# A change to a kernel

A Trainium2 kernel in Tile. Each change is traced through the code before it is run; then its result is given, and at the end why.

## The inputs

From the reference program:

~~~python
D_MODEL = 1024
BATCH = 1
SEQ = 512
DEPTH = 2
GRID_W = 64
CTX_LEN = 256
N_MIXERS = 2
N_MLA = (DEPTH + 1) // 2
N_HYENA = DEPTH // 2
MLA_HEADS = 16
QK_NOPE = 64
QK_ROPE = 32
QK_DIM = QK_NOPE + QK_ROPE
V_HEAD = 64
Q_LORA = 512
KV_LORA = 256
ROPE_THETA = 10000.0
Q_BLOCK = 128
HY_BANDS = 16
HY_POS_DIM = 1 + 2 * HY_BANDS
HY_FILTER_HIDDEN = 64
HY_DECAY_SLOW = math.log(100.0) / 1.5
HY_DECAY_FAST = math.log(100.0) / 0.3
HY_FILTER_INIT = 0.02
D_FF = 2816
EPS = 1e-6
F32 = jnp.float32
DEPTH_2 = 1
SSM_WIDTH = D_MODEL // 2
SSM_GROUP_SIZE = 16
SSM_GROUPS = SSM_WIDTH // SSM_GROUP_SIZE
SSM_STATE = 64
DT_MIN = 1e-3
DT_MAX = 1e-1
POOL_WIDTH = D_MODEL // 2
POOL_WINDOWS = (2, 4, 8, 16)
POOL_GROUPS = len(POOL_WINDOWS)
POOL_GROUP = POOL_WIDTH // POOL_GROUPS
N_IN = 2 * SSM_WIDTH + 2 * POOL_WIDTH + 2 * D_MODEL
_drawn_inputs = setup_inputs
def setup_inputs(seed=0):
    out = dict(first_inputs(seed))
    for name, value in second_inputs(seed + 1).items():
        if name != "x":
            out[name + "_2"] = value
    return out
def setup_inputs(seed=0):
    import zlib
    import numpy as np
    out = dict(_drawn_inputs(seed))
    spreads = {}
    factors = {'mla_g_q': 8.0,
     'hy_b_out': 8.0,
     'ffn_conv_b': 2.734,
     'b_in_2': 7.982,
     'ssm_log_dt_2': 45.384,
     'ssm_lam_re_2': 64.0,
     'ssm_lam_im_2': 38.432,
     'ssm_b_re_2': 54.736,
     'ssm_b_im_2': 58.968,
     'ssm_c_re_2': 56.36,
     'ssm_c_im_2': 55.88,
     'ssm_b_glu_2': 54.767}
    for name, (base, spread) in spreads.items():
        noise = np.random.default_rng([zlib.crc32(name.encode()), seed]).standard_normal(out[name].shape)
        drawn = base * np.exp(spread * noise) if base else spread * noise
        out[name] = jnp.asarray(drawn.astype(out[name].dtype))
    for name, factor in factors.items():
        out[name] = (out[name] * factor).astype(out[name].dtype)
    return out
~~~

## The kernel

This version passes the check below. Parts that the changes do not touch are left out, as marked.

~~~python
import math
from contextlib import ExitStack
import numpy as np
import concourse.bass as bass
import concourse.tile as tile
from concourse import mybir
F32 = mybir.dt.float32
F32R = mybir.dt.float32r
AF = mybir.ActivationFunctionType
ALU = mybir.AluOpType
AX = mybir.AxisListType
PSUM = bass.MemoryType.PSUM
DRAM = bass.MemoryType.DRAM
D = 1024
L = 512
LC = 256
KT = 8
# ... lines 18 to 21 left out
QK_SCALE = 1.0 / math.sqrt(96)
# ... lines 23 to 33 left out
for _n, _w in [
    ("nmix", 16), ("nffn", 16), ("gq", 4), ("gkv", 2), ("hbin", 24), ("hcw", 72), ("hcb", 24),
    ("hbout", 8), ("fcw", 264), ("fcb", 88), ("fing", 8), ("ng2", 8), ("bin2", 32), ("ssmd", 4),
    ("bglu", 4), ("pscale", 4), ("fng2", 8), ("modb", 96),
# ... lines 38 to 40 left out
NVEC = _off
def _cols(v):
    return np.asarray(v).reshape(-1, 128).T
def host_inputs(inp):
    f = lambda n: np.asarray(inp[n])
    out = {}
    out["xT"] = f("x")[0].T.reshape(8, 128, 512)
    out["ctxT"] = f("ctx")[0].T.reshape(8, 128, 256)
    out["c2"] = np.stack([_cols(f("c")[0]), _cols(f("c_ctx"))], axis=2).reshape(128, 16)
    out["crow"] = f("c").reshape(1, 1024)
    vecs = {
        "nmix": _cols(f("norm_mix_g")), "nffn": _cols(f("norm_ffn_g")), "gq": _cols(f("mla_g_q")),
        "gkv": _cols(f("mla_g_kv")), "hbin": _cols(f("hy_b_in")), "hcw": _cols(f("hy_conv_w")),
# ... lines 54 to 56 left out
        "pscale": _cols(f("pool_scale_2")), "fng2": _cols(f("final_norm_g_2")), "modb": _cols(f("mod_b")),
    }
    out["vecs"] = np.concatenate([vecs[n] for n in VEC], axis=1)
    def blocks(w, kt):
        k, n = w.shape
        nm = n // 128
        a = w.reshape(kt, 128, nm, 128).transpose(2, 0, 1, 3).reshape(nm * kt, 128, 128)
# ... lines 64 to 70 stand in the diff
    rot = np.concatenate([np.arange(8, 16), np.arange(0, 8), np.arange(24, 32), np.arange(16, 24)])
    pe = wdkv[:, 256:]
    out["wdkv"] = blocks(np.concatenate([wdkv[:, :256], pe[:, rot], pe[:, rot], pe, pe], axis=1), 8)
    wuq = f("mla_w_uq")[0].reshape(512, 16, 96)
    wuq = np.concatenate([wuq, wuq[:, :, 64:][:, :, rot]], axis=2).reshape(512, 2048)
    out["wuq"] = blocks(wuq, 4)
    out["wuk"] = blocks(f("mla_w_uk")[0], 2)
    out["wuv"] = f("mla_w_uv")[0].reshape(2, 128, 4, 256).transpose(2, 1, 0, 3).reshape(4, 128, 512)
# ... lines 79 to 82 left out
    for l in range(2):
        b = blocks(wup[l], 8).reshape(2, 22, 128, 1024).transpose(1, 0, 2, 3)
        up.append(b.reshape(44, 128, 1024))
        for hf in range(2):
            dn.append(blocks(wdn[l][hf * 1408:(hf + 1) * 1408], 11))
# ... lines 88 to 90 left out
    for q, e in enumerate(((), (0,), (1, 2), (3, 4, 5, 6, 7))):
        order += [16 + 2 * q, 8 + 2 * q, 17 + 2 * q, 9 + 2 * q] + list(e)
    out["hyin"] = blocks(f("hy_w_in")[0], 8)[order]
    out["hyout"] = blocks(f("hy_w_out")[0], 8)
    out["fw1"] = f("hy_f_w1")[0]
    out["fw2"] = f("hy_f_w2")[0]
    out["fw3"] = f("hy_f_w3")[0]
    out["fvec"] = np.stack([f("hy_f_b1")[0], f("hy_f_freq1")[0], f("hy_f_b2")[0], f("hy_f_freq2")[0]], axis=1)
    out["decay"] = f("hy_decay")
    out["dbias"] = f("hy_d_bias")
# ... lines 101 to 115 left out
    def hc(a):
# ... lines 117 to 121 left out
def constants():
# ... lines 123 to 134 left out
    qtab = np.concatenate([np.ones((64, L)), cos, sin], axis=0) * QK_SCALE
    ktab = np.concatenate([sin, sin, cos, cos], axis=0)
# ... lines 137 to 142 left out
    out["zT"] = z.T.astype(np.float32)
    out["negt"] = (-t).reshape(128, 4).astype(np.float32)
# ... lines 145 to 149 left out
    fw = np.stack([c, s, -c, -s], axis=0).transpose(3, 0, 2, 1).reshape(128, 4, 4, 128)
    fw = np.concatenate([fw[:, 0], fw[:, 1], fw[:, 2, 2:], fw[:, 3, 2:]], axis=1).reshape(128, 1536)
    iv = (np.stack([c, s], axis=0) / 512.0).transpose(1, 0, 2, 3).reshape(128, 1024)
    out["fwt"] = fw.astype(np.float32)
    out["ivt"] = iv.astype(np.float32)
    out["ident"] = np.eye(128, dtype=np.float32)
    rc = []
    for win in (2, 4, 8, 16):
        rc.append(1.0 / np.minimum(pos + 1, win))
    out["rcnt"] = np.concatenate(rc).astype(np.float32).reshape(1, 2048)
    return out
def build(nc, tc, A, dbg=None):
    dbg = dbg or {}
    es = ExitStack()
    pe, act, dve = nc.tensor, nc.scalar, nc.vector
    def dump(name, ap):
        if name in dbg:
            nc.sync.dma_start(out=dbg[name], in_=ap)
    const = es.enter_context(tc.tile_pool(name="const", bufs=1))
    wp = es.enter_context(tc.tile_pool(name="wp", bufs=4))
    dram = es.enter_context(tc.tile_pool(name="dram", bufs=1, space=DRAM))
    vecs = const.tile([128, NVEC], F32, name="vecs")
    ident = const.tile([128, 128], F32, name="ident")
    ones = const.tile([128, 128], F32, name="ones")
    epst = const.tile([128, 1], F32, name="epst")
    mods = const.tile([128, 96], F32, name="mods")
# ... lines 176 to 183 stand in the diff
        o = VEC[name][0] + i
        return vecs[:, o:o + n]
    def low(n):
        return tc.high_priority(offset=-n)
    def opool(es_, name, bufs, **kw):
        if "space" not in kw:
            kw["reuse_waits"] = "tile"
        return es_.enter_context(tc.tile_pool(name=name, bufs=bufs, **kw))
    class Stream:
        def __init__(self, src, name, width=1024, ahead=1):
            self.src, self.name, self.blk, self.w, self.ahead = src, name, {}, width, ahead
        def load(self, b):
            if b in self.blk or b >= self.src.shape[0]:
                return
            w = self.w
            raw = wp.tile([128, w], F32, name=f"r_{self.name}_{b}", tag="raw")
            nc.sync.dma_start(out=raw, in_=self.src[b])
            hi = wp.tile([128, w], F32R, name=f"h_{self.name}_{b}", tag="whi")
            lo = wp.tile([128, w], F32R, name=f"l_{self.name}_{b}", tag="wlo")
            act.activation(hi, raw, AF.Copy)
            dve.tensor_tensor(out=lo, in0=raw, in1=hi.bitcast(F32), op=ALU.subtract)
            self.blk[b] = (hi, lo)
        def block(self, b):
            for i in range(self.ahead + 1):
                self.load(b + i)
            return self.blk[b]
        def unit(self, u):
            hi, lo = self.block(u // 8)
            o = (u % 8) * 128
            return hi[:, o:o + 128], lo[:, o:o + 128]
    def split(dsthi, dstlo, src):
        act.activation(dsthi, src, AF.Copy)
        dve.tensor_tensor(out=dstlo, in0=src, in1=dsthi.bitcast(F32), op=ALU.subtract)
    def mm3(ps, w, a, start, stop):
        pe.matmul(ps, w[0], a[0], start=start, stop=False)
        pe.matmul(ps, w[0], a[1], start=False, stop=False)
        pe.matmul(ps, w[1], a[0], start=False, stop=stop)
    def chunk(ps, ws, u0, acts, sl):
        n = len(acts)
        for k in range(n):
            mm3(ps, ws.unit(u0 + k), (acts[k][0][:, sl], acts[k][1][:, sl]), k == 0, k == n - 1)
    FULL = slice(0, L)
    HALVES = (slice(0, 256), slice(256, 512))
    def lead(pss, ws, u0s, acts):
        n = len(acts)
        for sl in HALVES:
            for k in range(n):
                for ps, u0 in zip(pss, u0s):
                    mm3(ps[:, sl], ws.unit(u0 + k), (acts[k][0][:, sl], acts[k][1][:, sl]), k == 0, k == n - 1)
    def stats(pp, tp, tiles, dim):
        w = tiles[0].shape[-1]
        accs = None
        for k, t in enumerate(tiles):
            sq = tp.tile([128, 256], F32, name=f"sq{k}", tag="sq", bufs=2)[:, :w]
            act.activation(sq, t, AF.Square)
            if accs is None:
                accs = sq
            else:
                a2 = tp.tile([128, 256], F32, name=f"sa{k}", tag="sa", bufs=2)[:, :w]
                dve.tensor_tensor(out=a2, in0=accs, in1=sq, op=ALU.add)
                accs = a2
        ps = pp.tile([128, L], F32, name="ps_st", tag="mm")
        pe.matmul(ps[:, :w], ones, accs, start=True, stop=True)
        sd = tp.tile([128, 256], F32, name="sd", tag="sd", bufs=1)[:, :w]
        act.activation(sd, ps[:, :w], AF.Sqrt, bias=epst, scale=1.0 / dim)
        rs = tp.tile([128, 256], F32, name="rs", tag="rs", bufs=3)[:, :w]
        dve.reciprocal(out=rs, in_=sd)
        return rs
    def affine(tp, t, rs, g, sh, hi, lo):
        w = t.shape[-1]
        y = tp.tile([128, 256], F32, name="ny", tag="ny", bufs=4)[:, :w]
        dve.scalar_tensor_tensor(out=y, in0=t, scalar=g, in1=rs, op0=ALU.mult, op1=ALU.mult)
        if sh is None:
            act.activation(hi, y, AF.Copy)
            dve.tensor_tensor(out=lo, in0=y, in1=hi.bitcast(F32), op=ALU.subtract)
        else:
            act.activation(hi, y, AF.Identity, bias=sh)
            dve.scalar_tensor_tensor(out=lo, in0=y, scalar=sh, in1=hi.bitcast(F32), op0=ALU.add, op1=ALU.subtract)
    def pair_tiles(pool, name, n, w=L, tag=None):
        his = [pool.tile([128, w], F32R, name=f"{name}h{k}", tag=tag or f"{name}h{k}") for k in range(n)]
        los = [pool.tile([128, w], F32R, name=f"{name}l{k}", tag=tag or f"{name}l{k}") for k in range(n)]
        return his, los
    def residual_gemm(pp, ws, acts, evac, u_of=lambda m: m * 8, klead=2, nhalf=2, nxt=None, after=None):
# ... lines 267 to 281 left out
        for i, sl in enumerate(HALVES):
            for m in range(KT - nhalf, KT):
                ps = pp.tile([128, L], F32, name="ps_r", tag="mm")
                chunk(ps[:, :256], ws, u_of(m), acts, sl)
                evac(m, sl, ps[:, :256])
            if after is not None:
                after(sl)
    def M(l, part, k=0, n=8):
        o = l * 48 + part * 8 + k
        return mods[:, o:o + n]
    gM0, gC0, gF0, gM1, gF1, gb1 = [moda[:, 8 * i:8 * i + 8] for i in range(6)]
    shc = moda[:, 48:56]
    def gain(dst, sc, g):
        dve.scalar_tensor_tensor(out=dst, in0=sc, scalar=1.0, in1=g, op0=ALU.add, op1=ALU.mult)
    def mod_row(mpool, cb, n):
        raw = mpool.tile([128, 1024], F32, name="mr", tag="mr", bufs=2)
        nc.sync.dma_start(out=raw, in_=A["modT"][n - 16])
        dve.tensor_tensor_reduce(raw, raw, cb, 1.0, 0.0, ALU.mult, ALU.add, mods[:, n:n + 1])
    def mod_bias(n0, n1):
        dve.tensor_tensor(out=mods[:, n0:n1], in0=mods[:, n0:n1], in1=V("modb", n0, n1 - n0), op=ALU.add)
    def load_cb(mpool):
        cb = mpool.tile([128, 1024], F32, name="cb")
        nc.sync.dma_start(out=cb, in_=A["crow"].broadcast_to([128, 1024]))
        act.activation(cb, cb, AF.Silu)
        return cb
    sc2 = const.tile([128, 16], F32, name="sc2")
    act.activation(sc2, c2, AF.Silu)
    es_a = ExitStack()
    rp = opool(es_a, "rp", 1, side="right")
    tp = opool(es_a, "tp0", 2, side="right")
    x0 = [rp.tile([128, L], F32, name=f"x0_{k}") for k in range(KT)]
    cts = [rp.tile([128, LC], F32, name=f"ct{k}") for k in range(KT)]
    def again(k, name):
        return rp.tile([128, L], F32, name=name, tag=f"x0_{k}")
    def againc(k, name):
# ... lines 317 to 330 stand in the diff
            dve.tensor_scalar(out=n, in0=a, scalar1=1.0 / TWO_PI, scalar2=0.25, op0=ALU.mult, op1=ALU.add)
            dve.tensor_scalar(out=n, in0=n, scalar1=MAGIC, scalar2=None, op0=ALU.add)
        else:
            dve.tensor_scalar(out=n, in0=a, scalar1=1.0 / TWO_PI, scalar2=MAGIC, op0=ALU.mult, op1=ALU.add)
        dve.tensor_scalar(out=n, in0=n, scalar1=MAGIC, scalar2=None, op0=ALU.subtract)
        r = tp.tile(shape, F32, name="rsr" + tag, tag="rsr" + tag, bufs=1)
        dve.scalar_tensor_tensor(out=r, in0=n, scalar=-C1, in1=a, op0=ALU.mult, op1=ALU.add)
        dve.scalar_tensor_tensor(out=r, in0=n, scalar=-C2, in1=r, op0=ALU.mult, op1=ALU.add)
        dve.scalar_tensor_tensor(out=r, in0=n, scalar=-C3, in1=r, op0=ALU.mult, op1=ALU.add)
        if quarter:
            dve.tensor_scalar(out=r, in0=r, scalar1=math.pi / 2, scalar2=None, op0=ALU.add)
        dve.tensor_scalar(out=r, in0=r, scalar1=PI32, scalar2=-PI32, op0=ALU.min, op1=ALU.max)
# ... lines 343 to 349 stand in the diff
            pe.matmul(ps[:64], wgt, src, start=True, stop=True)
            a = tp.tile([64, L], F32, name="fa", bufs=1)
            dve.tensor_scalar(out=a, in0=ps[:64], scalar1=fv[:, 2 * i:2 * i + 1], scalar2=fv[:, 2 * i + 1:2 * i + 2],
                              op0=ALU.add, op1=ALU.mult)
# ... lines 354 to 366 stand in the diff
            ps = pp.tile([128, L], F32, name="psr", tag="mm")
            pe.matmul(ps[0:1], src[:, 0:1], fw3[:, cs], start=True, stop=True)
            dve.tensor_tensor(out=db[:, cs], in0=ps[0:1], in1=db[:, cs], op=ALU.add)
        w3a = hp.tile([64, 1024], F32, name="w3a")
        dve.tensor_tensor(out=w3a, in0=fw3[:, :1024], in1=fw3[:, 1024:], op=ALU.add)
        dve.tensor_tensor(out=fw3[:, :1024], in0=fw3[:, :1024], in1=fw3[:, 1024:], op=ALU.subtract)
        w3 = (w3a, fw3)
# ... lines 374 to 381 stand in the diff
                w = tp.tile([128, W], F32, name="win", bufs=4)
                act.activation(w, dec, AF.Exp, scale=t["nt"][:, r:r + 1])
                win.append(w)
            for ab in range(2):
                th, tl = [], []
                for r in range(4):
                    ps = pp.tile([128, L], F32, name="psh", tag="mm")
                    pe.matmul(ps[:, :W], src[:, r::4], w3[ab][:, cs], start=True, stop=True)
                    a = tp.tile([128, W], F32, name="ta")
                    dve.tensor_tensor(out=a, in0=ps[:, :W], in1=win[r], op=ALU.mult)
                    if r == 0:
                        dve.tensor_copy(a[0:1, :], db[:, cs])
                    h_ = tp.tile([128, W], F32R, name="tah", bufs=5)
                    l_ = tp.tile([128, W], F32R, name="tal", bufs=5)
# ... lines 396 to 401 stand in the diff
                m = ab
                s = 1 - ab
                for q, (ta, tb), ops in (
                    (0, ([(4 * m, 0), (4 * m + 2, 2)], [(4 * m + 1, 1), (4 * m + 3, 3)]), (ALU.add, ALU.subtract)),
                    (2, ([(4 * m, 0), (8 + 2 * m, 2)], [(4 * s + 1, 1), (9 + 2 * s, 3)]),
                     (ALU.add, ALU.subtract) if ab == 0 else (ALU.subtract, ALU.add)),
                ):
                    ps = pp.tile([128, 2, W], F32, name="pac", tag="mm")
                    acc(ps[:, 0], ta)
                    acc(ps[:, 1], tb)
                    sb = tp.tile([128, W], F32, name="sb")
                    act.activation(sb, ps[:, 1], AF.Copy)
                    for e in range(2):
# ... lines 415 to 526 stand in the diff
    ph.close()
    es_a.close()
    es_o = ExitStack()
    op_ = opool(es_o, "op", 1, side="right")
# ... lines 531 to 536 stand in the diff
    wuv = Stream(A["wuv"], "wuv", width=512, ahead=0)
    vt, Qt, Pt, Tt, Ot = {}, {}, {}, {}, {}
    def proj_v(qr, j):
        uvh, uvl = wuv.block(qr)
        ps = pp.tile([128, L], F32, name="psv", tag="pj")
        js = slice(j * 128, (j + 1) * 128)
        for k in range(2):
            w = slice(k * 256, (k + 1) * 256)
            pe.matmul(ps[:, :256], ckh[k][:, js], uvh[:, w], start=(k == 0), stop=False)
            pe.matmul(ps[:, :256], ckl[k][:, js], uvh[:, w], start=False, stop=False)
            pe.matmul(ps[:, :256], ckh[k][:, js], uvl[:, w], start=False, stop=(k == 1))
        v = ap_.tile([128, 4, 2, 64], F32R, name="v", bufs=12)
        p3 = ps[:, :256].rearrange("p (h d) -> p h d", h=4)
        act.activation(v[:, :, 0, :], p3, AF.Copy)
        dve.tensor_tensor(out=v[:, :, 1, :], in0=p3, in1=v[:, :, 0, :].bitcast(F32), op=ALU.subtract)
        vt[qr, j] = v
    def proj_k(h, part):
        cs = (slice(0, L), KC)[part]
        w_ = cs.stop - cs.start
        psk = pp.tile([128, L], F32, name="psk", tag="pj")
        for k in range(2):
            mm3(psk[:, :w_], wuk.unit(h + k), (ckh[k][:, cs], ckl[k][:, cs]), k == 0, k == 1)
        for e in range(2):
            b = (h + e) % 3
            act.activation(Kh[b][0:64, cs], psk[64 * e:64 * e + 64, :w_], AF.Copy)
            dve.tensor_tensor(out=Kl[b][0:64, cs], in0=psk[64 * e:64 * e + 64, :w_],
                              in1=Kh[b][0:64, cs].bitcast(F32), op=ALU.subtract)
    def proj_q(h):
        psq = pp.tile([128, L], F32, name="psq", tag="pj")
        chunk(psq, wuq, h * 4, cq, FULL)
        qf = ap_.tile([128, L], F32, name="qf", bufs=1)
        dve.tensor_tensor(out=qf, in0=psq, in1=qtab, op=ALU.mult)
        Qh = ap_.tile([128, L], F32R, name="Qh")
        Ql = ap_.tile([128, L], F32R, name="Ql")
        split(Qh, Ql, qf)
        Qt[h] = (Qh, Ql)
    def score(h, i):
        kb = h % 3
        Qh, Ql = Qt[h]
        qs = slice(i * 128, (i + 1) * 128)
        pss = pp.tile([128, 1024], F32, name="pss", tag="sc", bufs=2)
        for ks in (slice(0, L), KC):
# ... lines 579 to 581 left out
        nm = ap_.tile([128, 1], F32, name="nm", bufs=4)
        dve.tensor_reduce(out=nm, in_=pss[:, :NK], axis=AX.X, op=ALU.max, negate=True)
        p = ap_.tile([128, NK], F32, name="p", bufs=8)
        sm = ap_.tile([128, 1], F32, name="sm", bufs=4)
# ... lines 586 to 595 stand in the diff
        for i in range(4):
            pe.transpose(pst[:, i * 128:(i + 1) * 128], Pt[h, i][:, j * 128:(j + 1) * 128], ident)
        pth = ap_.tile([128, L], F32R, name="pth", bufs=4)
        ptl = ap_.tile([128, L], F32R, name="ptl", bufs=4)
        split(pth, ptl, pst)
        Tt[h, j] = (pth, ptl)
    def pv_(h, j):
# ... lines 603 to 606 left out
        pe.matmul(Ot[h], vw, pth, start=(j == 0), stop=False)
        pe.matmul(Ot[h], vw, ptl, start=False, stop=(j == 5))
        if j == 5:
            pso = Ot.pop(h)
# ... lines 611 to 625 stand in the diff
        vq = (h + 2) // 4 if (h % 4 >= 2 and h + 2 < H) else None
        steps = [
            (score, n1, (h + 1, 0)), (proj_q, n2, (h + 2,)), (trans, True, (h, 0)),
            (proj_k, kk, (h + 2, 0)), (trans, True, (h, 1)), (pv_, True, (h, 0)),
            (score, n1, (h + 1, 1)), (trans, True, (h, 2)), (pv_, True, (h, 1)), (trans, True, (h, 3)),
            (proj_v, vq is not None, (vq, 3 * (h % 2))), (pv_, True, (h, 2)),
            (score, n1, (h + 1, 2)), (trans, True, (h, 4)), (pv_, True, (h, 3)),
            (proj_k, kk, (h + 2, 1)), (trans, True, (h, 5)),
# ... lines 634 to 642 stand in the diff
    xp = opool(es, "xp", 1)
    xs = [xp.tile([128, L], F32, name=f"x{k}") for k in range(KT)]
    for k in range(KT):
        nc.sync.dma_start(out=xs[k], in_=A["xT"][k])
    H_ = opool(es, "H", 1)
    tp = opool(es, "tp", 2)
    pp = opool(es, "pp", 6, space=PSUM)
    def tmp(name, dt_=F32, shape=(128, L)):
        return tp.tile(list(shape), dt_, name=name, tag="tmp", bufs=8)
    ph = ExitStack()
    hp = opool(ph, "hpo", 1)
# ... lines 654 to 663 stand in the diff
            dve.scalar_tensor_tensor(out=xs[m][:, sl], in0=ps, scalar=g[:, m:m + 1], in1=xs[m][:, sl],
                                     op0=ALU.mult, op1=ALU.add)
        return ev
    def norm_after(g, sh, his, los):
        def after(sl):
            rs = stats(pp, tp, [t[:, sl] for t in xs], D)
            for k in range(KT):
                affine(tp, xs[k][:, sl], rs, g[:, k:k + 1], sh[:, k:k + 1], his[k][:, sl], los[k][:, sl])
        return after
    up = Stream(A["wup"][0], "up0")
    hh, hl = pair_tiles(H_, "h", KT)
    residual_gemm(pp, Stream(A["wo"], "wo"), list(zip(oh, ol)), resid(M(0, 2)), nxt=up,
                  after=norm_after(gF0, M(0, 3), hh, hl))
    dump("x1", xs[3])
    ph.close()
    es_o.close()
    def conv3(ps, o, w0, w1, w2, b):
        act.activation(o, ps, AF.Identity, scale=w1, bias=b)
        dve.scalar_tensor_tensor(out=o[:, 1:L], in0=ps[:, 0:L - 1], scalar=w0, in1=o[:, 1:L], op0=ALU.mult, op1=ALU.add)
        dve.scalar_tensor_tensor(out=o[:, 0:L - 1], in0=ps[:, 1:L], scalar=w2, in1=o[:, 0:L - 1], op0=ALU.mult, op1=ALU.add)
    def ffn(l, ws, hh, hl, after, nxt, bg):
        ph = ExitStack()
        hp = opool(ph, f"hpf{l}", 1)
        gen = bg(ph)
        hx = list(zip(hh, hl))
        def step(n):
            with low(60):
                for _ in range(n):
                    next(gen, None)
        def fcw(tap, ch):
            return V("fcw", l * 132 + tap * 44 + ch)
        first = [None]
        def pair(p):
            if p == 0:
                psa, psg, first[0] = [pp.tile([128, L], F32, name="psl", tag="mm") for _ in range(3)]
                lead([psa, psg, first[0]], ws, [0, 8, 16], hx)
            else:
                if p == 1:
                    psa = first[0]
                else:
                    psa = pp.tile([128, L], F32, name="psa", tag="mm")
                    chunk(psa, ws, p * 16, hx, FULL)
                psg = pp.tile([128, L], F32, name="psg", tag="mm")
                chunk(psg, ws, p * 16 + 8, hx, FULL)
            oa, og = tmp("oa"), tmp("og")
            for ps, o, ch in ((psa, oa, p), (psg, og, 22 + p)):
                conv3(ps, o, fcw(0, ch), fcw(1, ch), fcw(2, ch), V("fcb", l * 44 + ch))
            act.activation(og, og, AF.Silu)
            dve.tensor_tensor(out=oa, in0=oa, in1=og, op=ALU.mult)
            mh = hp.tile([128, L], F32R, name=f"mh{p}", tag="mh", bufs=12)
# ... lines 714 to 720 stand in the diff
            residual_gemm(pp, wd, ms, resid(M(l, 5)), u_of=lambda m: m * 11, **kw)
        ms = [pair(p) for p in range(12)]
        down(0, ms[:11], nhalf=0)
        ms = ms[11:] + [pair(p) for p in range(12, 22)]
        step(1000)
        down(1, ms, nxt=nxt, after=after)
        ph.close()
# ... lines 728 to 735 stand in the diff
        gain(gF1, M(1, 4), V("nffn", 8, 8))
        dve.tensor_tensor(out=gb1, in0=M(1, 2), in1=V("hbout", 0, 8), op=ALU.mult)
        yield
    hyw = Stream(A["hyin"], "hyin")
    h1, l1 = pair_tiles(H_, "h", KT)
    ffn(0, up, hh, hl, norm_after(gM1, M(1, 0), h1, l1), hyw, bg_mods)
    hh, hl = h1, l1
    dump("mods", mods[:, 16:96])
    dump("x2", xs[3])
    up = Stream(A["wup"][1], "up1")
    def hyena(ws, hh, hl, after, nxt):
        ph = ExitStack()
        hp = opool(ph, "hpy", 1)
        x1t = [hp.tile([128, L], F32, name=f"x1_{i}") for i in range(KT)]
        bi = hp.tile([128, 24], F32, name="bi")
        fx = hp.tile([128, 24, 2], F32, name="fx")
        ph2 = ExitStack()
        hp = opool(ph2, "hpy2", 1)
        ft = wp.tile([128, 1024], F32, name="ft2", tag="raw")
        iv = hp.tile([128, 1024], F32, name="iv")
        nc.sync.dma_start(out=ft, in_=A["fwt"][:, :1024])
        nc.sync.dma_start(out=iv, in_=A["ivt"])
        fth = hp.tile([128, 1024], F32R, name="fth2")
        ftl = hp.tile([128, 1024], F32R, name="ftl2")
        split(fth, ftl, ft)
        hcw = lambda t: V("hcw", t * 24, 24)
        dve.tensor_tensor(out=bi, in0=hcw(0), in1=hcw(1), op=ALU.add)
        dve.tensor_tensor(out=bi, in0=bi, in1=hcw(2), op=ALU.add)
        dve.tensor_tensor(out=bi, in0=bi, in1=V("hbin", 0, 24), op=ALU.mult)
        dve.tensor_tensor(out=bi, in0=bi, in1=V("hcb", 0, 24), op=ALU.add)
        dve.tensor_tensor(out=fx[:, :, 0], in0=hcw(0), in1=V("hbin", 0, 24), op=ALU.mult)
        dve.tensor_tensor(out=fx[:, :, 1], in0=hcw(2), in1=V("hbin", 0, 24), op=ALU.mult)
        hx = list(zip(hh, hl))
# ... lines 769 to 771 left out
        W = 256
# ... lines 773 to 775 left out
        def fft(q, vh, vl):
            t256 = lambda name, tag, bufs=1: hp.tile([128, W], F32, name=name, tag=tag, bufs=bufs)
            hf, cs = q // 2, slice((q % 2) * W, (q % 2) * W + W)
# ... lines 779 to 834 left out
                py = pp.tile([128, 4, 128], F32, name="py", tag="bg", bufs=2)
# ... lines 836 to 848 left out
        for q in range(4):
            vh = hp.tile([128, 4, W], F32R, name="vh", bufs=2)
            vl = hp.tile([128, 4, W], F32R, name="vl", bufs=2)
            for i2 in range(2):
                i = 2 * q + i2
                pv = pp.tile([128, L], F32, name="pv", tag="mm")
# ... lines 855 to 870 left out
                cs = slice(i2 * 128, i2 * 128 + 128)
# ... lines 872 to 876 left out
        hp = opool(ph2, "hpy3", 1)
# ... lines 878 to 888 left out
    hh, hl = h1, l1
# ... lines 890 to 901 left out
    def ssm_prep(ph):
        tp = opool(ph, "tps", 1)
        def big(name, shape=(128, 8, 8, 16)):
# ... lines 905 to 924 left out
        range_sin(tp, un, ang, [128, 16], tag="s")
        range_sin(tp, uc, ang, [128, 16], quarter=True, tag="s")
# ... lines 927 to 935 left out
        dve.reciprocal(out=rd, in_=den)
# ... lines 937 to 996 left out
        for _ in range(3):
# ... lines 998 to 1002 left out
        u0, u1 = [big(n, (128, 16, 32)) for n in ("du0", "du1")]
# ... lines 1004 to 1009 left out
        while n < NJ:
# ... lines 1011 to 1015 left out
            sh = [128, 16, n]
# ... lines 1017 to 1029 left out
    def after2(sl):
        acc = []
        for g in (None, 1):
            a = None
            for k in range(KT):
                sq = tp.tile([128, 256], F32, name=f"sq{k}", tag="sq", bufs=2)
# ... lines 1036 to 1038 left out
                else:
                    a2 = tp.tile([128, 256], F32, name=f"sa{k}", tag="sa", bufs=2)
                    dve.tensor_tensor(out=a2, in0=a, in1=sq, op=ALU.add)
                    a = a2
            ps = pp.tile([128, L], F32, name="ps_st", tag="mm")
# ... lines 1044 to 1050 left out
        rs = []
        for v in (v2, v1):
            act.activation(v, v, AF.Sqrt)
            r = tp.tile([128, 256], F32, name="rs", tag="rs", bufs=3)
# ... lines 1055 to 1064 left out
    ph = ExitStack()
    hp = opool(ph, "hp2", 1)
    hh, hl = h1, l1
    hx = list(zip(hh, hl))
# ... lines 1069 to 1073 left out
        ps = pp.tile([128, L], F32, name="psp", tag="mm")
        chunk(ps, ws, pos_[0], hx, FULL)
        pos_[0] += 8
        act.activation(out, ps, func, bias=V("bin2", m))
    p0 = [pp.tile([128, L], F32, name=f"pl{i}", tag="mm") for i in range(2)]
    lead(p0, ws, [0, 8], hx)
    for m in range(4):
# ... lines 1081 to 1086 left out
        act.activation(ua.rearrange("p s j -> p j s"), ps.rearrange("p (j s) -> p j s", s=T), AF.Identity,
                       bias=V("bin2", m))
# ... lines 1089 to 1178 left out
        ps = pp.tile([128, L], F32, name="psp", tag="mm")
# ... lines 1180 to 1219 left out
        ps = pp.tile([128, L], F32, name="psp", tag="mm")
        chunk(ps, wg, m * 4, list(zip(ygh, ygl)), FULL)
        gt = tmp("gt")
        act.activation(gt, ps, AF.Sigmoid, bias=V("bglu", m))
# ... lines 1224 to 1248 left out
    def after3(sl):
        rs = stats(pp, tp, [t[:, sl] for t in xs], D)
# ... lines 1251 to 1271 left out
~~~

## The check

Each version is built for the chip and then run in the instruction-level simulator with its race detector on. The run must end, and the outputs must be finite and agree with the reference within bounds. A version can fail by a data race, a semaphore race, a deadlock, NaN or inf, wrong values, a read of memory that it has not written, or a refusal by the build. The simulator fills memory that was never written with NaN and refuses most reads of bytes that still belong to an earlier tile. Tile gives a tile its slot at its first write; tiles of one tag take their slots in the order in which the code first writes them, while other ready work may be reordered; a deadlock over slots is found when the kernel is built.

## Change 1, to the kernel above

~~~diff
--- before.py
+++ after.py
@@ -64,7 +64,7 @@
         a = a.reshape(nm * kt // 8, 8, 128, 128).transpose(0, 2, 1, 3)
         return a.reshape(nm * kt // 8, 128, 1024)
     mw = f("mod_w")
-    out["mod0"] = mw[0][:, :2048].reshape(8, 128, 2, 1024).transpose(0, 2, 1, 3).reshape(16, 128, 1024)
+    out["mod0"] = mw[0][:, :2048].reshape(8, 128, 2, 2, 512).transpose(3, 0, 1, 2, 4).reshape(16, 128, 1024)
     out["modT"] = np.concatenate([mw[0][:, 2048:].T, mw[1].T], axis=0).reshape(80, 128, 1024)
     out["wdq"] = blocks(f("mla_w_dq")[0], 8)
     wdkv = f("mla_w_dkv")[0]
@@ -176,8 +176,6 @@
     moda = const.tile([128, 64], F32, name="moda")
     c2 = const.tile([128, 16], F32, name="c2")
     nc.sync.dma_start(out=c2, in_=A["c2"])
-    nc.sync.dma_start(out=vecs, in_=A["vecs"])
-    nc.sync.dma_start(out=ident, in_=A["ident"])
     nc.gpsimd.memset(ones, 1.0)
     nc.gpsimd.memset(epst, EPS)
     def V(name, i=0, n=1):
@@ -317,14 +315,12 @@
         return rp.tile([128, LC], F32, name=name, tag=f"ct{k}")
     pp = opool(es_a, "pp0", 5, space=PSUM)
     psm = [pp.tile([2, 512], F32, name=f"psm{i}", tag="mm") for i in range(4)]
-    def hyena_inputs(hp):
-        t = {}
-        for n, sh, src in (("zT", [33, L], "zT"), ("fw1", [33, 64], "fw1"), ("fw2", [64, 64], "fw2"),
-                           ("fv", [64, 4], "fvec"), ("nt", [128, 4], "negt"), ("db", [1, 1024], "dbias"),
-                           ("fw3", [64, 2048], "fw3")):
+    def hyena_inputs(hp, t, n1):
+        for n, sh, src in (("zT", [33, L], A["zT"]), ("fw1", [33, 64], A["fw1"]), ("fw2", [64, 64], A["fw2"]),
+                           ("fv", [64, 4], A["fvec"]), ("fw3", [64, 2048], A["fw3"]), ("nt", [128, 4], A["negt"]),
+                           ("db", [1, 1024], A["dbias"]), ("dec", [128, 1024], A["decay"].broadcast_to([128, 1024])))[len(t):n1]:
             t[n] = hp.tile(sh, F32, name=n)
-            nc.sync.dma_start(out=t[n], in_=A[src])
-        return t
+            nc.sync.dma_start(out=t[n], in_=src)
     def range_sin(tp, out, a, shape, quarter=False, tag=""):
         n = tp.tile(shape, F32, name="rsn" + tag, tag="rsn" + tag, bufs=1)
         if quarter:
@@ -343,7 +339,7 @@
         act.activation(out, r, AF.Sin)
     Hd = dram.tile([2, 8, 128, 512], F32, name="Hd")
     def hyena_filter(hp, tp, pp, t):
-        fw3, fv, db = t["fw3"], t["fv"], t["db"]
+        fv = t["fv"]
         src, wgt = t["zT"], t["fw1"]
         for i in range(2):
             ps = pp.tile([128, L], F32, name="psf", tag="mm")
@@ -354,13 +350,13 @@
             g = hp.tile([64, L], F32, name=f"fg{i}")
             range_sin(tp, g, a, [64, L])
             src, wgt = g, t["fw2"]
+            yield
+        fw3, db = t["fw3"], t["db"]
         tabs = []
         for c0, w in ((0, 1024), (1024, 512)):
-            raw = wp.tile([128, w], F32, name="ftr", tag="raw")
-            nc.sync.dma_start(out=raw, in_=A["fwt"][:, c0:c0 + w])
-            hi = wp.tile([128, w], F32R, name="fth", tag="whi")
-            lo = wp.tile([128, w], F32R, name="ftl", tag="wlo")
-            split(hi, lo, raw)
+            hi = hp.tile([128, w], F32R, name=f"fth{c0}")
+            lo = hp.tile([128, w], F32R, name=f"ftl{c0}")
+            split(hi, lo, t["fwt"][c0 // 1024])
             tabs += [(hi[:, o:o + 128], lo[:, o:o + 128]) for o in range(0, w, 128)]
         for hf in range(2):
             cs = slice(hf * 512, hf * 512 + 512)
@@ -374,8 +370,7 @@
         W = 256
         for qd in range(4):
             cs = slice(qd * W, qd * W + W)
-            dec = tp.tile([128, W], F32, name="dec", bufs=2)
-            nc.sync.dma_start(out=dec, in_=A["decay"][:, cs].broadcast_to([128, W]))
+            dec = t["dec"][:, cs]
             act.activation(dec, dec, AF.Abs)
             win = []
             for r in range(4):
@@ -396,6 +391,7 @@
                     split(h_, l_, a)
                     th.append(h_)
                     tl.append(l_)
+                yield
                 def acc(ps, terms):
                     for i, (o, r) in enumerate(terms):
                         mm3(ps, tabs[o], (th[r], tl[r]), i == 0, i == len(terms) - 1)
@@ -415,112 +411,173 @@
                         o = tp.tile([128, W], F32, name="ho", bufs=3)
                         dve.tensor_tensor(out=o, in0=ps[:, 0], in1=sb, op=ops[e])
                         nc.sync.dma_start(out=Hd[qd // 2, 2 * (q + e) + ab][:, (qd % 2) * W:(qd % 2) * W + W], in_=o)
+                    yield
     es_f = ExitStack()
     fhp = opool(es_f, "fhp", 1)
     ftp = opool(es_f, "ftp", 2)
     fpp = opool(es_f, "fpp", 3, space=PSUM)
-    fin_ = hyena_inputs(fhp)
-    for n in range(16):
-        raw = wp.tile([128, 1024], F32, name="rmod", tag="raw")
-        nc.sync.dma_start(out=raw, in_=A["mod0"][n])
-        for i in range(2):
-            pe.matmul(psm[2 * (n % 2) + i], sc2[:, 2 * (n // 2):2 * (n // 2) + 2], raw[:, i * 512:(i + 1) * 512],
-                      start=(n < 2), stop=(n >= 14))
-        if n == 9:
-            for k in range(KT):
-                nc.sync.dma_start(out=x0[k], in_=A["xT"][k])
+    fin_ = {}
+    hyena_inputs(fhp, fin_, 4)
+    nc.sync.dma_start(out=vecs, in_=A["vecs"])
+    nc.sync.dma_start(out=ident, in_=A["ident"])
+    filt = hyena_filter(fhp, ftp, fpp, fin_)
+    mraw = {}
+    def mod_load(n0, n1):
+        for n in range(n0, n1):
+            mraw[n] = wp.tile([128, 1024], F32, name="rmod", tag="raw")
+            nc.sync.dma_start(out=mraw[n], in_=A["mod0"][n])
+    def mod_mm(n0, n1):
+        for n in range(n0, n1):
+            k = n % 8
+            for i in range(2):
+                pe.matmul(psm[2 * (n // 8) + i], sc2[:, 2 * k:2 * k + 2], mraw[n][:, i * 512:(i + 1) * 512],
+                          start=(k == 0), stop=(k == 7))
+    scc = const.tile([128, 16], F32, name="scc")
+    def mod_cols(hf):
+        scr = [tp.tile([128, L], F32, name="scr", tag="zf", bufs=3)[0:2] for _ in range(2)]
+        act.activation(scr[0], psm[2 * hf], AF.Copy)
+        dve.tensor_copy(scr[1], psm[2 * hf + 1])
+        pst = pp.tile([128, 16], F32, name="pst0", tag="mm")
+        for n in range(8):
+            pe.transpose(pst[:, 2 * n:2 * n + 2], scr[n // 4][:, (n % 4) * 128:(n % 4 + 1) * 128], ident[0:2, 0:2])
+        pv = pst.rearrange("p (j n s) -> p j s n", j=2, s=2)
+        o = slice(4 * hf, 4 * hf + 4)
+        for s_, g in ((0, gM0), (1, gC0)):
+            d = scc[:, 8 * s_ + 4 * hf:8 * s_ + 4 * hf + 4]
+            dve.tensor_tensor(out=d, in0=pv[:, 1, s_], in1=V("modb", 8 + 4 * hf, 4), op=ALU.add)
+            gain(g[:, o], d, V("nmix", 4 * hf, 4))
+        for s_, dst in ((0, mods[:, o]), (1, shc[:, o])):
+            dve.tensor_tensor(out=dst, in0=pv[:, 0, s_], in1=V("modb", 4 * hf, 4), op=ALU.add)
+    def rstd(tiles, dim):
+        w = tiles[0].shape[-1]
+        acc = None
+        for t in tiles:
+            sq = tp.tile([128, L], F32, name="sqf", tag="sqf", bufs=1)[:, :w]
+            act.activation(sq, t, AF.Square)
+            if acc is not None:
+                a2 = tp.tile([128, L], F32, name="saf", tag="saf")[:, :w]
+                dve.tensor_tensor(out=a2, in0=acc, in1=sq, op=ALU.add)
+                sq = a2
+            acc = sq
+        return rstd_of(acc, dim)
+    def rstd_of(acc, dim):
+        w = acc.shape[-1]
+        ps = pp.tile([128, L], F32, name="ps_st", tag="mm")
+        pe.matmul(ps[:, :w], ones, acc, start=True, stop=True)
+        rs = tp.tile([128, L], F32, name="rsf", tag="rsf", bufs=1)[:, :w]
+        act.activation(rs, ps[:, :w], AF.Sqrt, bias=epst, scale=1.0 / dim)
+        dve.reciprocal(out=rs, in_=rs)
+        return rs
+    def modulate(t, g, sh, hi, lo):
+        z = tp.tile([128, L], F32, name="zf", tag="zf", bufs=3)[:, :t.shape[-1]]
+        act.activation(z, t, AF.Identity, scale=g, bias=sh)
+        split(hi, lo, z)
+    ph = ExitStack()
+    hp = opool(ph, "hp0", 1, side="right")
+    hh, hl = pair_tiles(hp, "h", KT)
+    ch_, cl_ = pair_tiles(hp, "c", KT, LC)
+    hx = list(zip(hh, hl))
+    hc = list(zip(ch_, cl_))
+    ktab = hp.tile([128, L], F32, name="ktab")
+    mod_load(0, 4)
+    next(filt)
+    hyena_inputs(fhp, fin_, 9)
+    fin_["fwt"] = []
+    for c0, w in ((0, 1024), (1024, 512)):
+        raw = wp.tile([128, w], F32, name="ftr", tag="raw")
+        nc.sync.dma_start(out=raw, in_=A["fwt"][:, c0:c0 + w])
+        fin_["fwt"].append(raw)
+    for k in range(KT):
+        nc.sync.dma_start(out=x0[k], in_=A["xT"][k])
+    mod_mm(0, 4)
+    mod_load(4, 8)
+    next(filt)
+    mod_mm(4, 8)
+    rs = rstd(x0, D)
+    for k in range(KT):
+        dve.tensor_tensor(out=x0[k], in0=x0[k], in1=rs, op=ALU.mult)
+    mod_cols(0)
+    for k in range(4):
+        modulate(x0[k], gM0[:, k:k + 1], M(0, 0, k, 1), hh[k], hl[k])
     for k in range(KT):
         nc.sync.dma_start(out=cts[k], in_=A["ctxT"][k])
-    pst = pp.tile([128, 32], F32, name="pst0", tag="mm")
-    for j in range(2):
-        scr = rp.tile([128, 1024], F32, name="scr", tag="mr", bufs=2)[0:2]
-        for i in range(2):
-            act.activation(scr[:, i * 512:(i + 1) * 512], psm[2 * j + i], AF.Copy)
-        for n in range(8):
-            pe.transpose(pst[:, 16 * j + 2 * n:16 * j + 2 * n + 2], scr[:, n * 128:(n + 1) * 128], ident[0:2, 0:2])
-    pv = pst.rearrange("p (j n s) -> p j s n", j=2, s=2)
-    scc = const.tile([128, 16], F32, name="scc")
-    for s_, dst in ((0, mods[:, 0:8]), (1, shc)):
-        dve.tensor_tensor(out=dst, in0=pv[:, 0, s_], in1=V("modb", 0, 8), op=ALU.add)
-        dve.tensor_tensor(out=scc[:, 8 * s_:8 * s_ + 8], in0=pv[:, 1, s_], in1=V("modb", 8, 8), op=ALU.add)
-    gain(gM0, scc[:, 0:8], V("nmix", 0, 8))
-    gain(gC0, scc[:, 8:16], V("nmix", 0, 8))
-    rsx = [stats(pp, tp, [t[:, sl] for t in x0], D) for sl in HALVES]
-    rsc = stats(pp, tp, cts, D)
-    with low(1200):
-        hyena_filter(fhp, ftp, fpp, fin_)
+    nc.sync.dma_start(out=ktab, in_=A["ropet"][:, L:])
+    for n in range(8, 16):
+        mod_load(n, n + 1)
+        next(filt)
+        mod_mm(n, n + 1)
+        if n == 11:
+            rs = rstd(cts, D)
+            for k in range(KT):
+                dve.tensor_tensor(out=cts[k], in0=cts[k], in1=rs, op=ALU.mult)
+    wdkv = Stream(A["wdkv"], "wdkv")
+    for b in range(3):
+        wdkv.load(b)
+    mod_cols(1)
+    for k in range(4, 8):
+        modulate(x0[k], gM0[:, k:k + 1], M(0, 0, k, 1), hh[k], hl[k])
+    dump("hx", hh[3].bitcast(F32))
+    for k in range(KT):
+        modulate(cts[k], gC0[:, k:k + 1], shc[:, k:k + 1], ch_[k], cl_[k])
+    psx = [pp.tile([128, L], F32, name="psx", tag="mm") for _ in range(3)]
+    for k in range(KT):
+        for m in range(3):
+            mm3(psx[m], wdkv.unit(m * 8 + k), hx[k], k == 0, k == 7)
+        next(filt, None)
+    for _ in filt:
+        pass
     es_f.close()
     es_mla = ExitStack()
     mp = opool(es_mla, "mp", 1)
-    ph = ExitStack()
-    hp = opool(ph, "hp0", 1, side="right")
     qtab = mp.tile([128, L], F32, name="qtab")
-    ktab = hp.tile([128, L], F32, name="ktab")
     nc.sync.dma_start(out=qtab, in_=A["ropet"][:, :L])
-    nc.sync.dma_start(out=ktab, in_=A["ropet"][:, L:])
-    hh, hl = pair_tiles(hp, "h", KT)
-    ch_, cl_ = pair_tiles(hp, "c", KT, LC)
-    for sl, rs in zip(HALVES, rsx):
-        for k in range(KT):
-            affine(tp, x0[k][:, sl], rs, gM0[:, k:k + 1], M(0, 0, k, 1), hh[k][:, sl], hl[k][:, sl])
-    for k in range(KT):
-        affine(tp, cts[k], rsc, gC0[:, k:k + 1], shc[:, k:k + 1], ch_[k], cl_[k])
-    hx = list(zip(hh, hl))
-    hc = list(zip(ch_, cl_))
-    dump("hx", hh[3].bitcast(F32))
-    wdq = Stream(A["wdq"], "wdq")
-    cqf = [again(i, f"cqf{i}") for i in range(4)]
-    pl = [pp.tile([128, L], F32, name="psq", tag="mm") for _ in range(2)]
-    lead(pl, wdq, [0, 8], hx)
-    for m in range(4):
-        if m < 2:
-            ps = pl[m]
-        else:
-            ps = pp.tile([128, L], F32, name="psq", tag="mm")
-            chunk(ps, wdq, m * 8, hx, FULL)
-        act.activation(cqf[m], ps, AF.Copy)
-    with low(1500):
-        cb = load_cb(rp)
-        for i in range(16, 32):
-            mod_row(rp, cb, i)
-        mod_bias(16, 32)
-    wdkv = Stream(A["wdkv"], "wdkv")
     NK = L + LC
-    ckvf = [(again(4 + i, f"ckx{i}"), againc(i, f"ckc{i}")) for i in range(2)]
+    ckvf = [(again(i, f"ckx{i}"), againc(i, f"ckc{i}")) for i in range(2)]
     Kh = [mp.tile([128, NK], F32R, name=f"Kh{i}") for i in range(3)]
     Kl = [mp.tile([128, NK], F32R, name=f"Kl{i}") for i in range(3)]
     ckh, ckl = pair_tiles(mp, "ck", 2, NK)
     cqh, cql = pair_tiles(mp, "cq", 4)
     KC = slice(L, NK)
+    wdq = Stream(A["wdq"], "wdq")
     for m in range(3):
-        psx = pp.tile([128, L], F32, name="psx", tag="mm")
-        chunk(psx, wdkv, m * 8, hx, FULL)
         psc = pp.tile([128, L], F32, name="psc", tag="mm")
         chunk(psc[:, :LC], wdkv, m * 8, hc, slice(0, LC))
-        if m == 0:
-            for sl in HALVES:
-                rs = stats(pp, tp, [t[:, sl] for t in cqf], 512)
-                for k in range(4):
-                    affine(tp, cqf[k][:, sl], rs, V("gq", k), None, cqh[k][:, sl], cql[k][:, sl])
         if m < 2:
-            act.activation(ckvf[m][0], psx, AF.Copy)
+            act.activation(ckvf[m][0], psx[m], AF.Copy)
             act.activation(ckvf[m][1], psc[:, :LC], AF.Copy)
         else:
-            kpx, kpc = again(6, "kpx"), againc(2, "kpc")
-            u0, u1 = again(7, "u0")[0:64], tp.tile([64, L], F32, name="u1", bufs=1)
-            dve.tensor_tensor(out=u0, in0=psx[0:64, :], in1=ktab[0:64, :], op=ALU.mult)
-            dve.tensor_tensor(out=u1, in0=psx[64:128, :], in1=ktab[64:128, :], op=ALU.mult)
+            kpx, kpc = again(2, "kpx"), againc(2, "kpc")
+            u0, u1 = again(3, "u0")[0:64], again(4, "u1")[0:64]
+            dve.tensor_tensor(out=u0, in0=psx[2][0:64, :], in1=ktab[0:64, :], op=ALU.mult)
+            dve.tensor_tensor(out=u1, in0=psx[2][64:128, :], in1=ktab[64:128, :], op=ALU.mult)
             dve.tensor_tensor(out=kpx[64:128], in0=u0, in1=u1, op=ALU.add)
             act.activation(kpc[64:128], psc[64:128, :LC], AF.Copy)
             for i in range(3):
                 split(Kh[i][64:128, :L], Kl[i][64:128, :L], kpx[64:128])
                 split(Kh[i][64:128, KC], Kl[i][64:128, KC], kpc[64:128])
-        if m == 1:
-            for sl in HALVES + (KC,):
-                src = [ckvf[k][1] if sl is KC else ckvf[k][0][:, sl] for k in range(2)]
-                rs = stats(pp, tp, src, 256)
+    acc = None
+    for m in range(4):
+        ps = pp.tile([128, L], F32, name="psq", tag="mm")
+        chunk(ps, wdq, m * 8, hx, FULL)
+        act.activation(cqh[m], ps, AF.Copy, scale=V("gq", m))
+        dve.scalar_tensor_tensor(out=cql[m], in0=ps, scalar=V("gq", m), in1=cqh[m].bitcast(F32),
+                                 op0=ALU.mult, op1=ALU.subtract)
+        sq = tp.tile([128, L], F32, name="sqf", tag="sqf", bufs=1)
+        act.activation(sq, ps, AF.Square)
+        if m:
+            a2 = tp.tile([128, L], F32, name="saf", tag="saf")
+            dve.tensor_tensor(out=a2, in0=acc, in1=sq, op=ALU.add)
+            sq = a2
+        acc = sq
+        if m == 0:
+            for sl, src in ((slice(0, L), [t[0] for t in ckvf]), (KC, [t[1] for t in ckvf])):
+                rs = rstd(src, 256)
                 for k in range(2):
-                    affine(tp, src[k], rs, V("gkv", k), None, ckh[k][:, sl], ckl[k][:, sl])
+                    y = tp.tile([128, L], F32, name="zf", tag="zf", bufs=3)[:, :src[k].shape[-1]]
+                    dve.scalar_tensor_tensor(out=y, in0=src[k], scalar=V("gkv", k), in1=rs, op0=ALU.mult, op1=ALU.mult)
+                    split(ckh[k][:, sl], ckl[k][:, sl], y)
+    rs = rstd_of(acc, 512)
+    dve.tensor_tensor(out=qtab, in0=qtab, in1=rs, op=ALU.mult)
     cq = list(zip(cqh, cql))
     dump("cq", cqh[1].bitcast(F32))
     dump("ck", ckh[1].bitcast(F32))
@@ -531,6 +588,8 @@
     ph = ExitStack()
     pp = opool(ph, "ppa", 1, space=PSUM)
     ap_ = opool(ph, "ap", 2)
+    rowp = opool(ph, "rowp", 1)
+    cb = load_cb(rowp)
     O = [op_.tile([128, L], F32, name=f"O{k}") for k in range(KT)]
     wuq = Stream(A["wuq"], "wuq")
     wuk = Stream(A["wuk"], "wuk", ahead=0)
@@ -586,10 +645,7 @@
         act.activation(p, pss[:, :NK], AF.Exp, bias=nm, accum_out=sm)
         rsm = ap_.tile([128, 1], F32, name="rsm", bufs=4)
         dve.reciprocal(out=rsm, in_=sm)
-        if i < 3:
-            act.activation(p, p, AF.Copy, scale=rsm)
-        else:
-            dve.tensor_scalar(out=p, in0=p, scalar1=rsm, scalar2=None, op0=ALU.mult)
+        act.activation(p, p, AF.Copy, scale=rsm)
         Pt[h, i] = p
     def trans(h, j):
         pst = pp.tile([128, L], F32, name="pst", tag="tr", bufs=2)
@@ -611,15 +667,19 @@
             ot = ap_.tile([64, L], F32, name="ot", bufs=1)
             act.activation(ot, pso[64:128, :], AF.Copy)
             dve.tensor_tensor(out=O[h // 2][64 * (h % 2):64 * (h % 2) + 64, :], in0=pso[0:64, :], in1=ot, op=ALU.add)
-    proj_q(0)
     proj_k(0, 0)
     proj_k(0, 1)
+    proj_v(0, 0)
+    proj_q(0)
+    proj_v(0, 1)
     proj_q(1)
     for i in range(4):
         score(0, i)
-        proj_v(0, i)
+        if i > 1:
+            proj_v(0, i)
     proj_v(0, 4)
     proj_v(0, 5)
+    nrow = 16
     for h in range(H):
         n1, n2 = h + 1 < H, h + 2 < H
         kk = n2 and h % 2 == 0
@@ -634,9 +694,13 @@
             (proj_v, vq is not None, (vq, 3 * (h % 2) + 1)), (score, n1, (h + 1, 3)), (pv_, True, (h, 4)),
             (proj_v, vq is not None, (vq, 3 * (h % 2) + 2)), (pv_, True, (h, 5)),
         ]
-        for fn, ok, args in steps:
+        for n, (fn, ok, args) in enumerate(steps):
             if ok:
                 fn(*args)
+            if n in (8, 17) and nrow < 40:
+                with low(60):
+                    mod_row(rowp, cb, nrow)
+                nrow += 1
     ph.close()
     es_mla.close()
     dump("O", O[3])
@@ -654,10 +718,7 @@
     oh, ol = pair_tiles(hp, "o", KT)
     for k in range(KT):
         split(oh[k], ol[k], O[k])
-    cb = load_cb(hp)
-    for i in range(32, 48):
-        mod_row(hp, cb, i)
-    mod_bias(32, 48)
+    mod_bias(16, 40)
     gain(gF0, M(0, 4), V("nffn", 0, 8))
     def resid(g):
         def ev(m, sl, ps):
@@ -714,7 +775,7 @@
             ml = hp.tile([128, L], F32R, name=f"ml{p}", tag="ml", bufs=12)
             split(mh, ml, oa)
             if p > 0:
-                step(4)
+                step(4 if p < 14 else 1)
             return mh, ml
         def down(hf, ms, **kw):
             wd = Stream(A["wdn"][l * 2 + hf], f"dn{l}{hf}")
@@ -728,8 +789,10 @@
     def bg_mods(ph):
         mpool = opool(ph, "modb", 1)
         cb = load_cb(mpool)
-        for i in range(48, 96):
+        for i in range(40, 96):
             mod_row(mpool, cb, i)
+            if i == 47:
+                mod_bias(40, 48)
             yield
         mod_bias(48, 96)
         gain(gM1, M(1, 1), V("nmix", 8, 8))
~~~

### Trace

**Step 1. Hunks in order.**
- `mod0` is repacked to (half, k, p, part, 512).
- The `vecs` and `ident` loads move later on the sync queue.
- `hyena_inputs` fills a dict in slices and gains `dec`.
- `hyena_filter` becomes a generator. Its tables move from `wp` tags to `hp` tiles `fth{c0}`/`ftl{c0}`, and `dec` becomes a slice of a loaded tile.
- The prologue is rewritten: `mod_load`, `mod_mm`, `mod_cols`, `rstd`, `rstd_of`, `modulate`. It adds tags `zf` (3 bufs), `sqf` (1), `saf` (pool default 2) and `rsf` (1) in `tp0`.
- `psx` becomes three live PSUM tiles. `wdkv` runs before `wdq`, and the q normalisation moves into `qtab`.
- Attention gains pool `rowp`, reordered first projections, an ACT-only scaling of `p`, and `mod_row` calls in the step loop.
- `mod_bias(16, 40)` follows, the FFN background loop starts at 40, and `step` slows from p = 14.

**Step 2. Do the repacked indices agree?** `reshape(8, 128, 2, 2, 512).transpose(3, 0, 1, 2, 4)` gives block n = 8·half + k, with columns part·512 + c. `mod_mm` multiplies with `sc2[:, 2 * k:2 * k + 2]` into `psm[2 * (n // 8) + i]`. At n = 0 these are psm[0] and psm[1] with start; n = 7 stops them; n = 8 starts psm[2] and psm[3]; n = 15 stops those. In `mod_cols`, column 2n of `pst` comes from `scr[n // 4]`, so (j, n, s) is part, block in half, stream. Part 0 gets the shift bias at `4 * hf` and part 1 the scale bias at `8 + 4 * hf`. The indices agree.

**Step 3. Who writes inputs before they are read?** `hyena_inputs(fhp, fin_, 4)` loads zT, fw1, fw2 and fv. That covers the first two `next(filt)`, which use only `fv`, `fw1` and `fw2`. The second call, with `len(t)` = 4, loads fw3, nt, db and dec (the list has 8 entries, so 9 is harmless). `fin_["fwt"]` is filled before the third `next`, which is at n = 8. `vecs` and `ident` are loaded before `mod_cols(0)` in code. Every name has its writer.

**Step 4. Can the `raw` slots starve?** `wp` has four. mraw0–3 fill them. The two `ftr` tiles follow, taking slots freed by `mod_mm(0, 4)`. mraw4 and mraw5 take the other two. mraw6 and mraw7 can take the slots that the matmuls of mraw4 and mraw5 free; the `split` of `ftr` also depends only on its own DMA. No cycle is formed here.

**Step 5. PSUM tag `mm` in `pp0`, five slots.** In first-write order: psm0, psm1, `ps_st`, `pst0`, psm2, psm3, `ps_st`, `pst0`, then three `psx`, then `psc`. psm0 and psm1 are released by the two copies in `mod_cols(0)`. At most three `psx` plus `psc` plus one more are live, so five suffice. `fpp` adds three, making eight banks.

**Step 6. `rstd`, tag `sqf`, one slot.** Lines:
`sq = tp.tile([128, L], F32, name="sqf", tag="sqf", bufs=1)[:, :w]`
`act.activation(sq, t, AF.Square)`
`dve.tensor_tensor(out=a2, in0=acc, in1=sq, op=ALU.add)`
Is the first square out of its slot before the second is written? Run `rstd(x0, D)`:
- Trip 0: tile S0 of `sqf` is written from x0[0]. `acc` is None, so there is no add, and `acc = sq` makes acc equal to S0 itself.
- Trip 1: S1 of `sqf` is to be written from x0[1]. The only slot holds S0. S0 is still to be read by the add `a2 = S0 + S1`, so its release comes after that add.
- The add reads S1, so it cannot run before the Square that writes S1. That Square cannot run before S0 is released.

The cycle is: Square(S1) needs release(S0), release(S0) needs add(S0, S1), add needs Square(S1). Reordering other ready work cannot help, because each link is a data or slot dependence.

Trip 2 would have been sound: `acc` is then an A tile of `saf`, S1 having had its last read in trip 1, and `saf` with two slots alternates. So only the first add fails, but it always fails. The old `stats` gave the same pattern `tag="sq", bufs=2`, so S0 and S1 lived side by side.

**Step 7. The same pattern elsewhere.** `rstd(cts, D)` and `rstd(src, 256)` (two tiles) repeat it. So does the `wdq` loop: at m = 0 `acc = sq`, and at m = 1 a new one-slot `sqf` is written by `act.activation(sq, ps, AF.Square)` before the add reads both.

**Step 8. Could a space refusal come before?** The prologue is the tight place among those that the change touches. Bytes per partition:
- const: vecs 682·4 = 2728, padded 2752; ident and ones 1024; epst 32; mods 384; moda 256; c2, sc2, scc 192. Sum 4640.
- wp: 12 · 4096 = 49152.
- rp: 16384 + 8192 = 24576.
- tp0: zf 6144, sqf 2048, saf 4096, rsf 2048. Sum 14336.
- hp0: 32768 + 16384 + 2048 = 51200.
- fhp: zT 2048, fw1 and fw2 512, fv and nt 64, fw3 8192, db 4096, dec 4096, fg 4096, w3a 4096, tables 12288. Sum 39488.
- ftp: fa, rsn, rsr 6144; win 4096; ta 2048; tah and tal 10240; sb 2048; ho 3072. Sum 27648.

The total is 211040. The Trainium skill's SBUF page puts about 208 KiB, 212992 bytes, in reach on trn2. The printed tiles fit with about 1,800 bytes left; lines left out could hold small tiles, unseen here.

**Step 9. Remaining places.** `cql` reads one PSUM input (`ps`) and one SBUF input (`cqh`), which the PSUM page allows for VectorE. `qtab` multiplied by `rs` applies a per-column scale common to all partitions, so q stays correct with `cqh` unnormalised. `u0`, `u1` and `kpx` take tags x0_3, x0_4 and x0_2, free after `modulate`. In attention, `n in (8, 17)` over 16 heads offers 32 chances and 24 rows are taken, 16 to 39. `mod_bias(16, 40)` covers them, bg adds 40 to 95, and bias 40–48 and 48–96 cover those. With `step(4)` for p = 1 to 13, 52 background steps run, the later pairs add 8, and `step(1000)` would empty any rest.

**Step 10. Weighing.** Indices, inputs, banks and the space total hold on the printed lines. The one-slot `sqf` tag asks for two live tiles in the first addition of `rstd(x0, D)`, on every schedule, and this is a slot cycle found when the kernel is built. The nearest rival is a space refusal, whose printed sum stays under the limit. The forecast is a deadlock over `sqf`.

Verdict before the run: it deadlocks (chance of passing: 4 in 100).

### Result

The version deadlocked.

~~~text
DeadlockException: Deadlock detected!
Tile sqf_243 (needed by I-244, InstActivation from kernel.py::456) is waiting for a slot of tag 'sqf' (without tag= or offset=, a tile's tag is its name) of pool 'tp0' (bufs=1); all of that tag's slots are held by sqf_241.
Tile rmod_521 (needed by I-522, InstDMACopy from kernel.py::428) is waiting for a slot of tag 'raw' of pool 'wp' (bufs=4); all of that tag's slots are held by rmod_328, rmod_391, rmod_416, rmod_441.
If the tiles on a line above must be live at the same time, raise bufs= for their tag or give some of them another tag.
  line 1330, in kernel: with tile.TileContext(nc) as tc:
~~~

## Trying a fix

Steps 6 and 7 found it: sqf_243 is the second Square of `rstd(x0, D)`, sqf_241 the first, still `acc`. The waiting rmod_521 follows from it. Doubling `sqf` would pass step 8's limit, so sums move to `saf`, added in place, in both places.

~~~diff
--- before.py
+++ after.py
@@ -451,13 +451,10 @@
     def rstd(tiles, dim):
         w = tiles[0].shape[-1]
-        acc = None
-        for t in tiles:
+        acc = tp.tile([128, L], F32, name="saf", tag="saf")[:, :w]
+        act.activation(acc, tiles[0], AF.Square)
+        for t in tiles[1:]:
             sq = tp.tile([128, L], F32, name="sqf", tag="sqf", bufs=1)[:, :w]
             act.activation(sq, t, AF.Square)
-            if acc is not None:
-                a2 = tp.tile([128, L], F32, name="saf", tag="saf")[:, :w]
-                dve.tensor_tensor(out=a2, in0=acc, in1=sq, op=ALU.add)
-                sq = a2
-            acc = sq
+            dve.tensor_tensor(out=acc, in0=acc, in1=sq, op=ALU.add)
         return rstd_of(acc, dim)
     def rstd_of(acc, dim):
@@ -563,11 +560,11 @@
         dve.scalar_tensor_tensor(out=cql[m], in0=ps, scalar=V("gq", m), in1=cqh[m].bitcast(F32),
                                  op0=ALU.mult, op1=ALU.subtract)
-        sq = tp.tile([128, L], F32, name="sqf", tag="sqf", bufs=1)
-        act.activation(sq, ps, AF.Square)
         if m:
-            a2 = tp.tile([128, L], F32, name="saf", tag="saf")
-            dve.tensor_tensor(out=a2, in0=acc, in1=sq, op=ALU.add)
-            sq = a2
-        acc = sq
+            sq = tp.tile([128, L], F32, name="sqf", tag="sqf", bufs=1)
+            act.activation(sq, ps, AF.Square)
+            dve.tensor_tensor(out=acc, in0=acc, in1=sq, op=ALU.add)
+        else:
+            acc = tp.tile([128, L], F32, name="saf", tag="saf")
+            act.activation(acc, ps, AF.Square)
         if m == 0:
             for sl, src in ((slice(0, L), [t[0] for t in ckvf]), (KC, [t[1] for t in ckvf])):
~~~

Each sum now holds one `saf` slot and each later square leaves `sqf` after its add. The tightest place is the `wdq` loop at m = 0: its sum keeps one `saf` slot while the two `rstd(src, 256)` sums use the other in turn, so two suffice. The space total is unchanged. The risk left is a fault in attention or the filter that the deadlock hid; the printed counts there speak for a pass. Chance of passing: 80 in 100.

The patched version passed the check.

The pass confirms that the held first square was the fault and that two `saf` slots suffice. It does not show that `sqf` with two slots would be refused, and neither hunk was tested alone; the patched version was not run on a chip. The patch cures the fault: every sum now finds its slots. It gives up no part of the change, and the adds of a sum already followed one another.

## Why change 1 failed

Two tiles that one instruction reads must be live at once, so a tag of one slot cannot serve both; the message names sqf_241 as the holder and, if the tiles must be live together, asks for more `bufs=` or another tag. The `rmod` line is a consequence: the waiting `mod_mm` writes `psm[2]` and `psm[3]`, first written after this `ps_st` in tag `mm`.

On a chip. The build stops while the instructions are being ordered, so no program exists and nothing reaches a chip.

The trace in hindsight. The forecast was right, and step 6 decided it. One clause of step 3 is false: the first two `next(filt)` do not use only `fv`, `fw1` and `fw2`, since the first also reads `zT` through `src, wgt = t["zT"], t["fw1"]`. The same first call loads `zT`, so the step's conclusion stands.

Step 7 rightly names the other places as one pattern. It leaves out that in the `wdq` loop, `rstd(src, 256)` at `m == 0` already asks for `sqf` while `acc` holds it, before m = 1; no run reached that alone. The first addition of that `rstd(src, 256)` would need three `sqf` tiles live, the outer `acc` and its own two, so `sqf` with two slots would still deadlock there, whatever the space. The patched version covers these places.

Step 8 recounts to 211040 bytes. The patched version keeps the tags, slots and tile sizes of `tp0`, which stays at 14336, so its pass shows that the space fits, unseen lines included, though not the exact total. The pass also bears out the index and bias readings of steps 2 and 9.

To carry over. When a running sum starts by keeping the first temporary as its accumulator, count the tiles of that tag live at the first addition: at least two are needed, plus one for each earlier tile of the tag that is still held then, so a tag of `bufs=1` deadlocks unless the accumulator has its own tag.
